# A change to a kernel

A Trainium2 kernel in raw Bass. Each change is traced through the code before it is run; then its result is given, and at the end why.

## The inputs

From the reference program:

~~~python
D_MODEL = 1024
BATCH = 1
SEQ = 512
DEPTH = 1
CHUNK = 64
Q_BLOCK = 128
PLE_DIM = 256
D_MIX = D_MODEL
D_ATTN = D_MIX // 2
D_CONV = D_MIX - D_ATTN
N_HEADS_A = 4
HEAD_DIM_V = D_ATTN // N_HEADS_A
HEAD_DIM_QK = HEAD_DIM_V // 2
CONV_WIDTH = 3
N_IN_PARTS = 8
D_IN = 4 * D_ATTN + 4 * D_CONV
EPS = 1e-6
SUBLN_EPS = 1e-5
N_META = 16
MLA_HEADS = 8
MLA_Q_RANK = 384
MLA_KV_RANK = 256
MLA_NOPE = 128
MLA_ROPE = 64
MLA_V = 128
ROPE_HALF = MLA_ROPE // 2
ROPE_THETA = 10000.0
GLA_HEADS = 4
GLA_DK = D_MODEL // 2
GLA_DV = D_MODEL
GLA_HK = GLA_DK // GLA_HEADS
GLA_HV = GLA_DV // GLA_HEADS
GLA_GATE_RANK = 16
GLA_TAU = 16.0
GLA_CHUNK = 16
PEER_HEADS = 8
PEER_NKEYS = 128
PEER_EXPERTS = PEER_NKEYS * PEER_NKEYS
PEER_QDIM = 256
PEER_HALF = PEER_QDIM // 2
PEER_TOPK = 16
PEER_BLOCK = 16
SPLITS = (MLA_Q_RANK, MLA_KV_RANK, MLA_ROPE, GLA_DK, GLA_DK, GLA_DV, GLA_GATE_RANK, GLA_DV, D_MODEL, D_MODEL)
_drawn_inputs = setup_inputs
def setup_inputs(seed=0):
    out = dict(first_inputs(seed))
    for name, value in second_inputs(seed + 1).items():
        if name != "x":
            out[name + "_2"] = value
    return out
def setup_inputs(seed=0):
    import zlib
    import numpy as np
    out = dict(_drawn_inputs(seed))
    spreads = {}
    factors = {'lambda_k1': 2.709,
     'lambda_q2': 2.903,
     'subln_gain': 3.712,
     'post_norm_gain': 2.822,
     'ple_norm_gain': 4.058,
     'norm_mix_2': 3.971,
     'mla_q_norm_2': 8.0,
     'mla_kv_norm_2': 8.0,
     'qn_nope_2': 8.0,
     'qn_pe_2': 8.0,
     'kn_nope_2': 8.0,
     'kn_pe_2': 8.0,
     'gla_b_a_2': 3.8,
     'gla_norm_2': 22.13,
     'norm_ffn_2': 25.768}
    for name, (base, spread) in spreads.items():
        noise = np.random.default_rng([zlib.crc32(name.encode()), seed]).standard_normal(out[name].shape)
        drawn = base * np.exp(spread * noise) if base else spread * noise
        out[name] = __import__('jax').numpy.asarray(drawn.astype(out[name].dtype))
    for name, factor in factors.items():
        out[name] = (out[name] * factor).astype(out[name].dtype)
    return out
~~~

## The kernel

This version passes the check below. Parts that the changes do not touch are left out, as marked.

~~~python
from contextlib import ExitStack
import numpy as np
import concourse.bass as bass
from concourse import mybir
F32 = mybir.dt.float32
BF16 = mybir.dt.bfloat16
F32R = mybir.dt.float32r
U32 = mybir.dt.uint32
ALU = mybir.AluOpType
ACT = mybir.ActivationFunctionType
AX_X = mybir.AxisListType.X
P = 128
# ... lines 13 to 41 left out
QUADS = T // 4
# ... lines 43 to 50 left out
LEAD = 3
HALVES = 2 * GROUPS
VSLOTS, CSLOTS = 6, 4
def quads_of(g):
    n = g - BEFORE
    return range(QUADS * n // BESIDE, QUADS * (n + 1) // BESIDE) if 0 <= n < BESIDE else range(0)
# ... lines 57 to 65 left out
CONST = {}
_at = 0
for _name, _n in (("ident", P), ("ones", P), ("heads64", P), ("rot", P), ("iota", P), ("dist", T),
# ... lines 69 to 121 left out
def psum_jobs():
# ... lines 123 to 183 left out
    for h in range(HP):
        if h + 1 < HP:
            jobs.append(("pq", h + 1))
        jobs.append(("ps", h))
# ... lines 188 to 208 left out
def build(nc, A):
    ctx = ExitStack()
    with ctx:
        def sb(name, shape, dt=F32):
            return ctx.enter_context(nc.sbuf_tensor(name, shape, dt))
        def sem(name):
            return ctx.enter_context(nc.semaphore(name))
# ... lines 216 to 229 left out
        ps = ctx.enter_context(nc.psum_tensor("ps", [P, 8, 512], F32))
# ... lines 231 to 251 left out
        qT = view(0, 4, T)
        kT = view(2048, 4, T)
        v_tok = view(4096, TT, 512)
        zaT = view(6144, 4, T)
        gT = view(8192, 4, T + 2)
        szT = view(10248, 4, T)
        mixin = view(12296, KD, T)
        FIRST_PARTS = (blocks(16392), blocks(12296))
        MIXIN_PARTS = (blocks(8192), blocks(12296))
        X1_PARTS = (h_lower[:, :, 0:T], blocks(12296))
        X2_PARTS = (blocks(20488), blocks(0))
        X3_PARTS = (blocks(0), blocks(9280))
        O_PARTS = (blocks(16384), blocks(9280))
        MIX_PARTS = (blocks(20480), blocks(4160))
        Q_PARTS = (blocks(16384), blocks(20480))
        probs = view(21512, 6, 512).rearrange("p (s m) k -> p s m k", s=3)
        weights_p = view(18440, 2, 512)
        pT_sb = view(16392, TT, TT, P)
        pin = view(20488, 2, T)
        cT = sqbuf[:, 2112:4160].rearrange("p (a b) -> p a b", a=4)
        mixedT = view(0, KD, T)
        x2_gained = view(0, KD, T)
        x3_gained = view(9280, KD, T)
        eT = view(4096, KD, T)
        sgT = view(8192, KD, T)
        qn = view(0, HM, T)
        qp = view(4096, 4, T)
        kn = view(6144, HM, TM)
        mv = view(10368, TT, 1024)
        mvm = view(14464, 1024)
        ya = qn
        cq = view(15488, 3, T)
        CQ_PARTS = [area_parts[:, at:at + 3 * T].rearrange("p (k t) -> p k t", k=3) for at in (10368, 15488)]
        ckv = view(17024, 2, TM)
        mpt = rt[:, :, :].rearrange("p a b -> p (a b)")[:, 0:TT * T].rearrange("p (i b t) -> p i b t", i=TT, b=TT)
        mptm = view(19584, T)
        mp = sq_hi[:, 0:3 * TM].rearrange("p (a b) -> p a b", a=3)
        kp_wide = [view(24016, TM), view(24544, TM)]
        kp = kp_wide[1]
        rot_tmp = view(19584, 1056)
        gq = sqbuf[:, 0:HG * T].rearrange("p (a b) -> p a b", a=HG)
        gk = view(21376, HG, TM)
        gv = view(15488, TT, 1024)
        gvm = view(20352, 1024)
        oT = view(9280, KD, T)
        la = view(13376, TM)
        bc = [view(13904, TM), view(25040, TM)]
        dec = view(14432, 8)
        gaT = view(23488, TM)
        wl = [view(24528, T), sqbuf[:, 2112:2112 + T]]
        ql = [view(14448, T), sqbuf[:, 2640:2640 + T]]
        kl = [sqbuf[:, 3152:3152 + TM], view(24016, T)]
        attT = sqbuf[:, 3680:3680 + T]
        state = view(8256, TT, HV)
        kdt = view(19584, TT + 1, P)
        qb = view(14976, T)
        mixT = view(4160, KD, T)
        mix_tmp = view(24576, 2, T)
        gate_a = rt[:, :, 0:1024].rearrange("p s (a b) -> p s a b", a=2)
        gate_s = sq_hi[:, 0:2048].rearrange("p (s a b) -> p s a b", s=2, a=2)
        pq = [view(24576, 2, T), view(0, 2, T)]
        sc = view(2048, HP, 2 * TT, P)
        at = 10240
        cand = view(at, TT, NCAND)
        hot_places = [view(at + 448, TT * TOPK, TOPK), view(at + 1472, TT * TOPK, TOPK)]
        topv = view(at + 2496, 2 * TT, TOPK)
        topi = view(at + 2624, 2 * TT, TOPK)
        topi_u = view(at + 2752, 2 * TT, TOPK).bitcast(U32)
        best = view(at + 2880, TT, TOPK)
        bpos_u = view(at + 2944, TT, TOPK).bitcast(U32)
        parts_u = view(at + 3008, 4, TT * TOPK).bitcast(U32)
        parts_f = view(at + 3264, 4, TT * TOPK)
        low_rows = view(at + 3520, TT * TOPK)
        turn_ij = view(at + 3584, 2, TT * TOPK)
        ent = view(at + 3712, TT, 3, P)
# ... lines 327 to 332 stand in the diff
        w_lo = rt[:, :, :].rearrange("p a b -> p (a b)")[:, 3 * T:4 * T]
        w_hi = cst[:, CONST["levels"][0]:CONST["levels"][0] + T // 2].bitcast(BF16)
        stage = view(0, 2, 8192)
        hid_out = [view(20480, EG, T), view(22528, EG, T)]
        h_first = sqbuf_parts[:, 0:KD * T].rearrange("p (k t) -> p k t", k=KD)
        h_rest = h_lower[:, :, 0:T]
        u_raw = [wring[:, WSLOT * n:WSLOT * n + 1024] for n in USLOT]
        u_two = [(wparts[:, WSLOT * n + 1024:WSLOT * n + 2048], wparts[:, WSLOT * n:WSLOT * n + 1024]) for n in USLOT]
        v_at = [(area, area_parts, 4096 * n) for n in range(4)] + [(wring, wparts, 4096 * n) for n in range(2)]
        v_raw = [m[:, at:at + 2048] for m, _, at in v_at]
        v_two = [(p[:, at + 2048:at + 4096].rearrange("p (j d) -> p j d", j=2),
                  p[:, at:at + 2048].rearrange("p (j d) -> p j d", j=2)) for _, p, at in v_at]
        gslot = [view(16384 + 2048 * i, 2048).rearrange("p (n j t) -> p n j t", n=PIECES, j=EG)
                 for i in range(2)]
        rt_flat, rt_flat_parts = [m[:, :, :].rearrange("p a b -> p (a b)") for m in (rt, rt_parts)]
        x_flat, x_flat_parts = [m[:, :, :].rearrange("p k t -> p (k t)") for m in (normed_x, h_lower)]
        coef = [rt_flat[:, 0:1024], rt_flat[:, 1024:2048], x_flat[:, 0:1024], x_flat[:, 1024:2048]]
        dead = CONST["levels"][0]
        c_two = [(cst_parts[:, dead:dead + 1024], rt_flat_parts[:, 0:1024]),
                 (cst_parts[:, dead + 1024:dead + 2048], rt_flat_parts[:, 1024:2048]),
                 (x_flat_parts[:, 2048:3072], x_flat_parts[:, 0:1024]),
                 (x_flat_parts[:, 3072:4096], x_flat_parts[:, 1024:2048])]
        wa2_sb = C("dist")[0:16, :]
        keys_sb = sb("keys_sb", [P, 2, P])
        consts_in = sem("consts_in")
        w_in = [sem(f"w_in{i}") for i in range(NW)]
        first_consts = sem("first_consts")
        x_first = [sem(f"x_first{m}") for m in range(4)]
        w_first = [sem(f"w_first{m}") for m in range(3)] + [w_in[0]]
        first_up = sem("first_up")
        first_low = sem("first_low")
        x_in = sem("x_in")
        p_in = sem("p_in")
        keys_in = sem("keys_in")
        filled = [sem(f"filled{i}") for i in range(NPAIR)]
        emptied = [sem(f"emptied{i}") for i in range(NPAIR)]
        weights_split = sem("weights_split")
        part_rounded = sem("part_rounded")
        query_up = sem("query_up")
        norm_part = sem("norm_part")
        h_rounded_k = sem("h_rounded_k")
        h_ready = sem("h_ready")
        gained = sem("gained")
        gained_up = sem("gained_up")
        gained_low = sem("gained_low")
        pair_made = sem("pair_made")
        pair_rounded = sem("pair_rounded")
        pair_split = sem("pair_split")
        x2_stored = sem("x2_stored")
        x2_in = sem("x2_in")
        squared = sem("squared")
        pair_added = sem("pair_added")
        squares = sem("squares")
        rooted = sem("rooted")
        normed = sem("normed")
        dve_step = sem("dve_step")
        act_step = sem("act_step")
        lam_ready = sem("lam_ready")
        stats_ready = sem("stats_ready")
        exp_done = sem("exp_done")
        probs_ready = sem("probs_ready")
        x2_ready = sem("x2_ready")
        latent_up = sem("latent_up")
        latent_low = sem("latent_low")
        roped = sem("roped")
        kp_doubled = sem("kp_doubled")
        neg_max = sem("neg_max")
        mprobs = sem("mprobs")
        zbias = sem("zbias")
        cumulated = sem("cumulated")
        level_diff = sem("level_diff")
        level_exp = sem("level_exp")
        level_qk = sem("level_qk")
        kd_diff = sem("kd_diff")
        kd_exp = sem("kd_exp")
# ... lines 408 to 413 left out
        hot = sem("hot")
# ... lines 415 to 417 left out
        hot_second = sem("hot_second")
        hot_gates = sem("hot_gates")
        gates_low = sem("gates_low")
        places_copied = sem("places_copied")
        gates_rounded = sem("gates_rounded")
# ... lines 423 to 447 left out
        def pair(key):
            n = JOB[key] % NPAIR
            return ps[:, 2 * n:2 * n + 2, :]
# ... lines 451 to 479 left out
        def spread_out(n):
            return ps[:, 4 + n % 3, :].rearrange("p (t n) -> p t n", t=4)
        block = ctx.enter_context(nc.Block())
        @block.sync
        def _(sp):
# ... lines 485 to 530 left out
            def store_piece(n, part):
                if part == 0:
                    sp.wait_ge(copied, (n + 1) * (QUADS // PIECES))
# ... lines 534 to 559 left out
            for t in range(TILES):
# ... lines 561 to 567 left out
                for n in quads_at(g, j):
                    if (n + 1) % (QUADS // PIECES) == 0:
                        parts += [(n // (QUADS // PIECES), part) for part in range(STORES)]
# ... lines 571 to 577 left out
                if t == TILES - len(USLOT) - 1:
                    sp.wait_ge(stored[1], 8 * PIECES * STORES)
                    sp.wait_ge(spread, QUADS)
                    load_gates(0)
                    sp.wait_ge(hot, QUADS)
# ... lines 583 to 604 left out
        def _(pe):
# ... lines 606 to 1087 left out
                level(h, 4)
                level(h, 5)
                output_quarter(h, 0)
                level(h, 6)
                output_quarter(h, 1)
                level(h, 7)
                output_quarter(h, 2)
                decayed_keys(h)
                output_quarter(h, 3)
                inside_chunks(h)
                state_steps(h)
            for h in (0, 1):
                sums(f"g{h}", ones, [[0, T]])
            from_states(HG - 1)
            project_h(("gg", 0))
            for h in (2, 3):
                sums(f"g{h}", ones, [[0, T]])
            for h in range(1, HG):
                project_h(("gg", h))
            for m in range(4):
                project_h(("tb", m))
                project_parts(("ob", m), O_PARTS, 2)
            for m in range(4):
                project_parts(("w2", m), MIX_PARTS, 3)
            def raw_query(h, pairs):
                key = ("pq", h)
                if pairs[0] == 0:
                    claim(key)
                up, low = split_arrived(f"pq{h}")
                for m in pairs:
                    pe.wait_ge(gained_low, 8 + m + 1)
                    for k in (2 * m, 2 * m + 1):
                        for a in range(2):
                            d = slice(a * P, (a + 1) * P)
                            mm = three(pair(key)[:, a, :], (up[:, k, d], low[:, k, d]),
                                       (X3_PARTS[0][:, k, :], X3_PARTS[1][:, k, :]), k == 0, k == KD - 1)
                if pairs[-1] == 3:
                    fills(mm, key)
            big_sums("ffn", T, (0, 1, 2))
            raw_query(0, (0,))
            big_sums("ffn", T, (3,))
            raw_query(0, (1, 2, 3))
            def query(h):
                if h == 1:
                    raw_query(1, range(4))
                else:
                    project_parts(("pq", h), Q_PARTS, 4, first=h == 2)
            for h in range(HP):
                if h + 1 < HP:
                    query(h + 1)
                key = ("ps", h)
                claim(key)
                when_emptied(pe, ("pq", h))
                for t in range(TT):
                    for a in range(2):
                        n = 2 * t + a
                        mm = pe.matmul(flat(key)[:, n * P:(n + 1) * P], pq[h % 2][:, a, t * P:(t + 1) * P],
                                       keys_sb[:, a, :], start=True, stop=True)
                fills(mm, key)
            def hidden(out, t):
                first, rest = u_two[t % len(USLOT)]
                for k in range(KD):
                    d = slice(k * P, (k + 1) * P)
                    pe.matmul(out, first[:, d], h_first[:, k, :], start=(k == 0), stop=False)
                    mm = pe.matmul(out, rest[:, d], h_rest[:, k, :], start=False, stop=(k == KD - 1))
                return mm
            def pre(g):
                for j in range(EG):
                    t = EG * g + j
                    pe.wait_ge(u_split, t + 1)
                    if g:
                        pe.wait_ge(gelu_done, t - EG + 1)
                    hidden(ps[:, j, :], t).then_inc(pre_done, 1)
                    for quad in quads_at(g, j):
                        spread_quad(quad)
            def spread_quad(n):
# ... lines 1164 to 1170 stand in the diff
                    pe.matmul(spread_out(n)[:, j, :], oneA[:, q, j, :], gateB[:, q, j, 0, :], start=True, stop=False)
                    mm = pe.matmul(spread_out(n)[:, j, :], oneA[:, q, j, :], gateB[:, q, j, 1, :], start=False, stop=True)
                mm.then_inc(spread, 1)
            def turn_entries():
                pe.wait_ge(entries, 1)
                for t in range(TT):
                    for j in range(3):
                        mm = pe.transpose(ps[:, 4 + t, j * P:(j + 1) * P], ent[:, t, j, :], ident)
                    mm.then_inc(turned, 1)
            def combine(n, order):
                pe.wait_ge(v_split, n + 1)
                pe.wait_ge(coef_done, n + 1)
                (v_first, v_rest), (c_first, c_rest) = v_two[n % VSLOTS], c_two[n % CSLOTS]
                for i, m in enumerate(order):
                    if n == 0 and i == 0:
                        pe.wait_ge(copied, QUADS)
                    if n == 0 and i == 4:
                        pe.wait_ge(gelu_done, EG * GROUPS)
                    d = slice(m * P, (m + 1) * P)
                    out = ps[:, m, :]
                    for j in range(2):
                        t = slice(j * T, (j + 1) * T)
                        pe.matmul(out, v_first[:, j, d], c_first[:, t], start=(n == 0 and j == 0), stop=False)
                        mm = pe.matmul(out, v_rest[:, j, d], c_rest[:, t], start=False,
                                       stop=(n == HALVES - 1 and j == 1))
                    if n == HALVES - 1:
                        mm.then_inc(out_done, 1)
                if n < HALVES - 1:
                    mm.then_inc(combined, 1)
            pe.wait_ge(h_split, 1)
            for key in LAST_JOBS:
                when_emptied(pe, key)
            for g in range(BEFORE):
                pre(g)
            turn_entries()
            for g in range(BEFORE, BEFORE + BESIDE):
                pre(g)
            for g in range(BEFORE + BESIDE, GROUPS):
                pre(g)
            combine(0, (4, 5, 6, 7, 0, 1, 2, 3))
            for n in range(1, HALVES):
                combine(n, range(KD))
        @block.scalar
        def _(act):
            steps = [0]
            def link(ins):
                steps[0] += 1
                ins.then_inc(act_step, 1)
                act.wait_ge(act_step, steps[0])
            def copy_out(key, dst, src, func=ACT.Copy, scale=1.0):
                when_filled(act, key)
                empties(act.activation(dst, src, func, scale=scale), key)
            def square(name, dst, src):
                k = NORM[name]
                back = 1 if (NORMS[k][2] or NORMS[k - 1][2]) else 2
                if k >= back:
                    when_filled(act, ("ss", NORMS[k - back][0]))
                act.activation(dst, src, ACT.Square).then_inc(squared, 1)
            def root(name, width, eps="eps"):
                k = NORM[name]
                if k >= 2:
                    act.wait_ge(normed, k - 1)
                when_filled(act, ("ss", name))
                r = rt[:, k % 2, 0:width]
                src = flat(("ss", name))[:, MF if width == TM and name != "mix" else slice(0, width)]
                empties(act.activation(r, src, ACT.Ln, bias=V(eps), scale=1.0 / NORMS[k][1]), ("ss", name))
                when_emptied(act, ("ss", name))
                act.activation(r, r, ACT.Exp, scale=-0.5).then_inc(rooted, 1)
            def square_two(name, m, src, width=T):
                k = NORM[name]
                if m == 0 and k:
                    when_filled(act, ("ss", NORMS[k - 1][0]))
                dst = sqbuf[:, 0:KD * width].rearrange("p (k t) -> p k t", k=KD)[:, 2 * m:2 * m + 2, :]
                act.activation(dst, src, ACT.Square).then_inc(squares, 1)
            def round_gained(turn, m, parts, src):
                act.wait_ge(gained, 4 * turn + m + 1)
# ... lines 1247 to 1453 left out
            def decay_terms(h):
# ... lines 1455 to 1464 left out
                link(act.activation(b, b, ACT.Exp, scale=-1.0))
# ... lines 1466 to 1542 left out
            def query(h):
                if h >= 2:
                    when_filled(act, ("ps", h - 2))
# ... lines 1546 to 1555 left out
            for h in range(HP):
# ... lines 1557 to 1561 left out
                copy_out(("ps", h), sc[:, h].rearrange("p a b -> p (a b)"), flat(("ps", h)))
# ... lines 1563 to 1567 left out
            def gelu(g, j):
# ... lines 1569 to 1571 left out
                act.activation(hid_out[g % 2][:, j, :], ps[:, j, :], ACT.Gelu, scale=float(SCALE)).then_inc(gelu_done, 1)
            def weigh_gates(n):
                q = n % 4
                act.wait_ge(hot_second, n + 1)
                if n >= 4:
                    act.wait_ge(spread, n - 3)
                for i in range(4):
                    t = 4 * n + i
                    ins = act.activation(gateB[:, q, i, 0, :], oneB[:, q, i, :], ACT.Copy, scale=entT[:, 2, t:t + 1])
# ... lines 1581 to 1595 left out
            for t in range(TT):
                act.wait_ge(turned, t + 1)
                act.activation(entT[:, :, t * P:(t + 1) * P],
                               ps[:, 4 + t, 0:3 * P].rearrange("p (a b) -> p a b", a=3), ACT.Copy
                               ).then_inc(turned_copied, 1)
            act.wait_ge(turned_copied, TT)
            act.activation(w_hi, entT[:, 2, :], ACT.Copy).then_inc(gates_rounded, 1)
            act.activation(iota_ps, C("iota"), ACT.Copy).then_inc(places_copied, 1)
            act.wait_ge(gates_split, 1)
            for n in range(LEAD):
                weigh_gates(n)
            for g in range(BEFORE, BEFORE + BESIDE):
                for j in range(EG):
                    gelu(g, j)
                    beside(EG * g + j)
                    for n in quads_at(g, j):
                        if n + LEAD < QUADS:
                            weigh_gates(n + LEAD)
# ... lines 1614 to 1630 left out
        def _(dve):
            steps = [0]
            def link(ins):
                steps[0] += 1
                ins.then_inc(dve_step, 1)
                dve.wait_ge(dve_step, steps[0])
# ... lines 1637 to 1656 left out
            def split_gained(turn, m, parts, src):
                dve.wait_ge(gained_up, 4 * turn + m + 1)
                x = slice(2 * m, 2 * m + 2)
                dve.tensor_tensor(parts[1][:, x, :], src[:, x, :], parts[0][:, x, :], ALU.subtract
# ... lines 1661 to 1668 left out
            link(dve.scalar_tensor_tensor(small[:, 4:5], small[:, 3:4], -LAMBDA_INIT, small[:, 2:3],
                                          ALU.add, ALU.subtract))
# ... lines 1671 to 1674 left out
            def split_norm(turn, name, gain, width, between={}):
                r = inverse(name, width)
                def lower(k):
                    dve.wait_ge(h_rounded_k, KD * turn + k + 1)
                    dve.tensor_tensor(h_lower[:, k, 0:width], normed_x[:, k, 0:width], h_upper[:, k, 0:width],
                                      ALU.subtract).then_inc(h_ready, 1)
# ... lines 1681 to 1689 left out
            def scale_first(g):
                r = rt[:, NORM["n1"] % 2, 0:T].unsqueeze(1).to_broadcast([P, 2, T])
# ... lines 1692 to 1694 left out
            def stats_a(u):
# ... lines 1696 to 1705 left out
                link(dve.tensor_reduce(st[:, 0:2], probs[:, u % 3, :, 0:nk], AX_X, ALU.max))
                dve.tensor_scalar(st[:, 2:4], st[:, 0:2], -SCALE_A, None, ALU.mult).then_inc(stats_ready, 1)
            def combine_a(u):
# ... lines 1709 to 1714 left out
                link(dve.reciprocal(st[:, 6:8], st[:, 4:6]))
                link(dve.tensor_scalar(weights_p[:, u % 2, 0:nk], probs[:, u % 3, 1, 0:nk], st[:, 7:8], small[:, 4:5],
# ... lines 1717 to 1719 left out
            def split_pair(n, parts, k, src):
                dve.wait_ge(pair_rounded, n + 1)
                dve.tensor_tensor(parts[1][:, k:k + 2, :], src[:, k:k + 2, :], parts[0][:, k:k + 2, :],
                                  ALU.subtract).then_inc(pair_split, 1)
            def conv_part(m):
                for a in (2 * m, 2 * m + 1):
                    dst = mixin[:, 4 + a, :]
                    link(dve.tensor_scalar(dst, gT[:, a, 0:T], V("conv", a), None, ALU.mult))
                    link(dve.scalar_tensor_tensor(dst, gT[:, a, 1:T + 1], V("conv", 4 + a), dst, ALU.mult, ALU.add))
                    link(dve.scalar_tensor_tensor(dst, gT[:, a, 2:T + 2], V("conv", 8 + a), dst, ALU.mult, ALU.add))
# ... lines 1730 to 1790 left out
            for m in range(4):
                when_emptied(dve, ("pg", m))
                sg = sgT[:, 2 * m:2 * m + 2, :]
                link(dve.tensor_tensor(sg, sg, eT[:, 2 * m:2 * m + 2, :], ALU.mult))
# ... lines 1795 to 1800 left out
            def scale_latent(c):
                r = rt[:, NORM["mix"] % 2, 0:T]
                when_filled(dve, ("cq", c))
                if c == 0:
                    ins = dve.tensor_tensor(cq[:, 0:2, :], pair(("cq", 0)), r.unsqueeze(1).to_broadcast([P, 2, T]),
# ... lines 1806 to 1817 left out
            dve.tensor_tensor(CQ_PARTS[1], cq, CQ_PARTS[0], ALU.subtract).then_inc(latent_low, 1)
# ... lines 1819 to 1822 left out
            def rope(n, key, dst, turned, cos, sin, tmp):
# ... lines 1824 to 1827 left out
                link(dve.tensor_tensor(dst, dst, cos, ALU.mult))
# ... lines 1829 to 1857 left out
            for g, names in enumerate(PART_GROUPS):
# ... lines 1859 to 1869 left out
                if g == ROTATE_AT - 1:
                    for b in range(2):
                        rope(b + 1, ("rot", b), qp[:, 2 * b:2 * b + 2, :], pair(("rot", b)),
                             C("cos", META, TM).unsqueeze(1).to_broadcast([P, 2, T]),
                             C("sin", META, TM).unsqueeze(1).to_broadcast([P, 2, T]),
                             rot_tmp[:, 0:1024].rearrange("p (a b) -> p a b", a=2))
            copy_values(LAST_VALUES[1])
            def stats_m(u):
# ... lines 1878 to 1882 left out
                link(dve.memset(unit_scores(u)[0:CHUNK, META + nk - CHUNK:META + nk], NEG))
                link(dve.tensor_reduce(st[:, 0:1], unit_scores(u), AX_X, ALU.max))
# ... lines 1885 to 1887 left out
            def probs_m(u):
# ... lines 1889 to 1891 left out
                link(dve.reciprocal(st[:, 3:4], st[:, 2:3]))
# ... lines 1893 to 1899 left out
            def level_difference(h, n):
                s = LEVELS[n - 1]
                b = bc[h % 2][:, 0:T].rearrange("p (b x) -> p b x", x=2 * s)
                mid = b[:, :, s - 1:s].to_broadcast([P, T // (2 * s), 2 * s])
                dve.tensor_tensor(wl[n % 2].rearrange("p (b x) -> p b x", x=2 * s), b, mid,
                                  ALU.subtract).then_inc(level_diff, 1)
            att = attT.rearrange("p (c t) -> p c t", c=TT)
            def mask(n):
                return C("levels", n * P, (n + 1) * P).unsqueeze(1).to_broadcast([P, TT, P])
# ... lines 1909 to 1920 left out
            def cumulate(h):
                b = bc[h % 2]
                dve.wait_ge(zbias, h + 1)
                link(dve.scalar_tensor_tensor(la, la, 0.0, b, ALU.min, ALU.subtract))
# ... lines 1925 to 1933 left out
            for h in range(HG):
# ... lines 1935 to 1952 left out
                dve.tensor_tensor(kl[0][:, 0:T].rearrange("p (c t) -> p c t", c=TT),
                                  b4[:, :, P - 1:P].to_broadcast([P, TT, P]), b4, ALU.subtract)
                dve.tensor_tensor(kl[0][:, T:TM], b[:, TM - 1:TM].to_broadcast([P, META]), b[:, T:TM],
                                  ALU.subtract).then_inc(kd_diff, 1)
# ... lines 1957 to 1969 left out
                link(dve.tensor_copy(state[:, 0, :], flat(key)[:, 0:HV]))
                for c in range(1, TT):
                    ins = dve.scalar_tensor_tensor(state[:, c, :], state[:, c - 1, :], dec[:, c - 1:c],
                                                   flat(key)[:, c * HV:(c + 1) * HV], ALU.mult, ALU.add)
                    if c < TT - 1:
                        link(ins)
# ... lines 1976 to 2008 left out
            def scale_query(h):
                key = ("pq", h)
                when_filled(dve, key)
                empties(dve.tensor_tensor(pq[h], pair(key), r.unsqueeze(1).to_broadcast([P, 2, T]), ALU.mult), key)
# ... lines 2013 to 2022 left out
            iota16 = C("iota", 0, TOPK)
            n_ent = TT * TOPK
            def best16(vals, index, src, n):
                for part in (slice(0, 8), slice(8, 16)):
                    for f in range(n):
                        ins = dve.max(vals[:, f, part], src[:, f, :])
                    link(ins)
                    for f in range(n):
                        ins = dve.max_index(index[:, f, part], vals[:, f, part], src[:, f, :])
                    link(ins)
                    if part.start == 0:
                        for f in range(n):
                            ins = dve.match_replace(src[:, f, :], vals[:, f, part], src[:, f, :], -3.0e38)
                        link(ins)
            def sum_places(h):
                heads = slice(h * TOPK, (h + 1) * TOPK)
                for a in range(2):
                    dve.wait_ge(places_weighed, 2 * h + a + 1)
                    ins = dve.tensor_reduce(ent[:, :, a, heads],
                                            hot_places[a].rearrange("p (t k) n -> p t k n", t=TT), AX_X, ALU.add)
                link(ins)
            for h in range(HP):
                when_emptied(dve, ("ps", h))
                best16(topv, topi_u, sc[:, h], 2 * TT)
                if h == 0:
                    dve.wait_ge(h_rounded, 1)
                    dve.scalar_tensor_tensor(h_rest, h_first, float(SCALE - 1), hs, ALU.mult, ALU.subtract
                                             ).then_inc(h_split, 1)
                else:
                    sum_places(h - 1)
                v4 = topv.rearrange("p (t a) k -> p t a k", a=2)
                for lo, hi, at, n in ((0, 4, 0, TOPK), (4, TOPK, CA, 4)):
                    ins = dve.tensor_tensor(cand[:, :, at:at + (hi - lo) * n].rearrange("p t (a b) -> p t a b", b=n),
                                            v4[:, :, 0, lo:hi].unsqueeze(3).to_broadcast([P, TT, hi - lo, n]),
                                            v4[:, :, 1, 0:n].unsqueeze(2).to_broadcast([P, TT, hi - lo, n]), ALU.add)
                link(ins)
                best16(best, bpos_u, cand, TT)
                heads = slice(h * TOPK, (h + 1) * TOPK)
                ins = dve.tensor_tensor(ent[:, :, 2, heads], best, best[:, :, 0:1].to_broadcast([P, TT, TOPK]),
                                        ALU.subtract)
                if h == HP - 1:
                    ins.then_inc(soft_diff, 1)
                pos = bpos_u.rearrange("p t k -> p (t k)")
                for n, (by, op) in enumerate(((4, ALU.logical_shift_right), (15, ALU.bitwise_and),
                                              (2, ALU.logical_shift_right), (3, ALU.bitwise_and))):
                    dve.tensor_scalar(parts_u[:, n, :], pos, by, None, op)
                link(dve.tensor_copy(topi, topi_u))
                link(dve.tensor_copy(parts_f, parts_u))
                dve.tensor_scalar(low_rows, parts_f[:, 0, :], float(CA // TOPK), None, ALU.is_ge)
                dve.tensor_tensor(turn_ij[:, 1, :], parts_f[:, 3, :], parts_f[:, 1, :], ALU.subtract)
                link(dve.scalar_tensor_tensor(turn_ij[:, 0, :], parts_f[:, 2, :], float(4 - CA // 4),
                                              parts_f[:, 0, :], ALU.add, ALU.subtract))
                link(dve.tensor_tensor(turn_ij, turn_ij, low_rows.unsqueeze(1).to_broadcast([P, 2, n_ent]), ALU.mult))
                link(dve.tensor_tensor(turn_ij, turn_ij, parts_f[:, 0:2, :], ALU.add))
                for a in range(2):
                    dve.tensor_tensor(hot_places[a], turn_ij[:, a, :].unsqueeze(2).to_broadcast([P, n_ent, TOPK]),
                                      iota16.unsqueeze(1).to_broadcast([P, n_ent, TOPK]),
                                      ALU.is_equal).then_inc(places_hot, 1)
            sum_places(HP - 1)
            dve.wait_ge(soft_exp, 1)
            for t in range(TT):
                e3 = ent[:, t, 2, :].rearrange("p (h k) -> p h k", h=HP)
                ins = dve.tensor_reduce(bsum[:, t, :], e3, AX_X, ALU.add)
            link(ins)
            link(dve.reciprocal(bsum, bsum))
            for t in range(TT):
                e3 = ent[:, t, 2, :].rearrange("p (h k) -> p h k", h=HP)
                ins = dve.tensor_tensor(e3, e3, bsum[:, t, :].unsqueeze(2).to_broadcast([P, HP, TOPK]), ALU.mult)
            ins.then_inc(entries, 1)
            def one_hots(n):
                q = n % 4
                tokens = slice(4 * n, 4 * n + 4)
                def across(key):
                    return entT[:, key, tokens].unsqueeze(2).to_broadcast([P, 4, P])
                iota = iota_ps.unsqueeze(1).to_broadcast([P, 4, P])
                if n >= 4:
# ... lines 2099 to 2105 stand in the diff
                    dve.wait_ge(stored[piece % 2], 16 * STORES * (piece // 2))
                dst = stage[:, piece % 2, :].rearrange("p (j t) -> p j t", t=HALF)
                dve.wait_ge(spread, n + 1)
                dve.tensor_copy(dst[:, :, 4 * i:4 * i + 4], spread_out(n).rearrange("p t n -> p n t")).then_inc(copied, 1)
            def split_v(n):
                dve.wait_ge(v_rounded, n + 1)
                first, rest = [m.rearrange("p j d -> p (j d)") for m in v_two[n % VSLOTS]]
                dve.scalar_tensor_tensor(rest, first, KEPT * TWO, v_raw[n % VSLOTS], ALU.mult, ALU.subtract
                                         ).then_inc(v_split, 1)
            def multiply_coefs(n):
                g = n // 2
                dve.wait_ge(g_in[g % 2], 16 * (g // 2 + 1))
                dve.wait_ge(hid_in[n % CSLOTS], 16 * (n // CSLOTS + 1))
                for j in range(2):
                    c = coef[n % CSLOTS][:, j * T:(j + 1) * T].rearrange("p (n t) -> p n t", t=HALF)
                    ins = dve.tensor_tensor(c, c, gslot[g % 2][:, :, 2 * (n % 2) + j, :], ALU.mult)
                ins.then_inc(coef_mult, 1)
            def split_coefs(n):
                dve.wait_ge(coef_rounded, n + 1)
                first, rest = c_two[n % CSLOTS]
                dve.scalar_tensor_tensor(rest, first, KEPT, coef[n % CSLOTS], ALU.mult, ALU.subtract
                                         ).then_inc(coef_done, 1)
            dve.wait_ge(turned_copied, TT)
# ... lines 2129 to 2134 stand in the diff
                if n + LEAD < QUADS:
                    one_hots(n + LEAD)
                add_quad(n)
            split_v(0)
            split_v(1)
            multiply_coefs(0)
            multiply_coefs(1)
            split_coefs(0)
            split_coefs(1)
            split_v(2)
            split_v(3)
            for n in range(2, HALVES):
                multiply_coefs(n)
                if n >= CSLOTS:
                    split_v(n)
                split_coefs(n)
            for m in range(KD):
                dve.wait_ge(out_done, m + 1)
                x = resid[:, m, 0:T]
                dve.scalar_tensor_tensor(x, ps[:, m, :], 1.0 / TWO_SUM, x, ALU.mult, ALU.add).then_inc(added, 1)
        @block.gpsimd
        def _(pool):
            pool.wait_ge(first_consts, 32)
            def split_group(i):
                name = SPLIT[i]
                g = WN[name]
                _, k, n, _ = WEIGHTS[g]
                pool.wait_ge(w_in[g % NW], 16 * (g // NW + 1))
                if i >= NU:
                    when_filled(pool, last_job(SPLIT[i - NU]))
                up, low = W_parts(name)
                step = min(k, max(1, PIECE // n))
                parts = [slice(a, a + step) for a in range(0, k, step)]
                if i >= len(SPLIT) - 2:
                    pool.wait_ge(query_up, i + 3 - len(SPLIT))
                else:
                    for d in parts:
                        ins = nc.gpsimd.tensor_copy(up[:, d, :], W(name)[:, d, :])
                    ins.then_inc(part_rounded, 1)
                    pool.wait_ge(part_rounded, i + 1)
                for d in parts:
                    ins = nc.gpsimd.tensor_tensor(low[:, d, :], W(name)[:, d, :], up[:, d, :], ALU.subtract)
                ins.then_inc(weights_split, 1)
            def lower_first(i):
                name = SPLIT[i]
                up, low = W_parts(name)
                for m in range(4):
                    k = slice(2 * m, 2 * m + 2)
                    if i == 0 and m < 3:
                        pool.wait_ge(first_up, m + 1)
                        pool.wait_ge(w_first[m], 16)
                    elif m in (0, 3):
                        pool.wait_ge(part_rounded, i + 1)
                        pool.wait_ge(w_in[WN[name]], 16)
                    ins = nc.gpsimd.tensor_tensor(low[:, k, :], W(name)[:, k, :], up[:, k, :], ALU.subtract)
                    if i == 0 and m < 3:
                        ins.then_inc(first_low, 1)
                ins.then_inc(weights_split, 1)
            lower_first(0)
            lower_first(1)
            for i in range(2, len(SPLIT) - 2):
                split_group(i)
            def weigh_places(h):
                i4 = topi.rearrange("p (t a) k -> p t a k", a=2)
                for a in range(2):
                    pool.wait_ge(places_hot, 2 * h + a + 1)
                    places = hot_places[a].rearrange("p (t k) n -> p t k n", t=TT)
                    nc.gpsimd.tensor_tensor(places, places, i4[:, :, a, :].unsqueeze(2)
                                            .to_broadcast([P, TT, TOPK, TOPK]), ALU.mult).then_inc(places_weighed, 1)
            def split_u(t):
                pool.wait_ge(u_rounded, t + 1)
                first, rest = u_two[t % len(USLOT)]
                for a in range(0, 1024, PIECE):
                    ins = nc.gpsimd.tensor_tensor(rest[:, a:a + PIECE], first[:, a:a + PIECE],
                                                  u_raw[t % len(USLOT)][:, a:a + PIECE], ALU.subtract)
                ins.then_inc(u_split, 1)
            split = 0
            for h in range(HP):
                if h == 1:
                    split_group(len(SPLIT) - 1)
                if h in (1, 2):
                    for split in range(2 * h - 2, 2 * h):
                        split_u(split)
                weigh_places(h)
                if h == 0:
                    split_group(len(SPLIT) - 2)
                if h >= 2:
                    for split in range(split + 1, split + 8):
                        split_u(split)
            def low_gates(n):
                pool.wait_ge(hot_second, n + 1)
                if n >= 4:
                    pool.wait_ge(spread, n - 3)
                w = w_lo[:, 4 * n:4 * n + 4].unsqueeze(2).to_broadcast([P, 4, P])
                nc.gpsimd.tensor_tensor(gateB[:, n % 4, :, 1, :], oneB[:, n % 4], w, ALU.mult).then_inc(gates_low, 1)
            for t in range(split + 1, TILES + 4):
                if t < TILES:
                    split_u(t)
                if t == EG * BEFORE + 3:
                    pool.wait_ge(gates_split, 1)
# ... lines 2235 to 2241 stand in the diff
        eng.wait_ge(s, value)
def tables():
    c = np.zeros((P, NCONST), np.float32)
    def put(name, m):
        at, n = CONST[name]
        c[:, at:at + n] = m
    r = np.arange(P)
    put("ident", np.eye(P))
    put("ones", 1.0)
    put("heads64", (r[:, None] // 64 == r[None, :] // 64))
    rot = np.zeros((P, P), np.float32)
    for m in range(P):
        low = m % ROPE < ROPE // 2
        rot[m + 32 if low else m - 32, m] = -1.0 if low else 1.0
    put("rot", rot)
    put("iota", r[None, :])
    col = np.arange(T)
    at = T - P + r[:, None]
    seen = col[None, :] // CHUNK <= at // CHUNK
    put("dist", np.where(seen, np.abs(at - col[None, :]), 1e30))
    j, i = r[:, None], r[None, :]
    levels = [j == i]
    for s in LEVELS:
        levels.append((j // (2 * s) == i // (2 * s)) & (j % (2 * s) < s) & (i % (2 * s) >= s))
    put("levels", np.concatenate(levels, 1))
    reset = np.ones(TM)
    reset[0::P] = 0.0
    put("reset", reset[None, :])
    half = ROPE // 2
    inv = (np.float32(10000.0) ** (-np.arange(half, dtype=np.float32) / np.float32(half))).astype(np.float32)
    pos = np.arange(TM).astype(np.float32)
    ang = (inv[r % half][:, None] * pos[None, :]).astype(np.float32)
    put("cos", np.cos(ang))
    put("sin", np.sin(ang))
    return c
def kernel(**inputs):
    import concourse.bacc as _bacc
    from concourse.bass_utils import run_bass_kernel_spmd as _run
    x = {n: np.asarray(a) for n, a in inputs.items()}
    f = np.float32
    def cols(a):
        return np.asarray(a).reshape(-1, P).T
    def feature_major(a):
        return np.ascontiguousarray(a.T.reshape(-1, P, a.shape[0]).transpose(1, 0, 2))
    vecs = np.zeros((P, NVEC), f)
    def put(name, m):
        at, n = VEC[name]
        vecs[:m.shape[0], at:at + n] = m
    put("pre", cols(x["pre_norm_gain"][0]))
    put("mix", cols(x["norm_mix_2"][0]))
    put("subln", cols(x["subln_gain"][0]))
    put("conv", x["conv_w"][0].reshape(3, 4, P).transpose(2, 0, 1).reshape(P, 12))
    put("post", cols(x["post_norm_gain"][0]))
    put("ple", cols(x["ple_norm_gain"][0]))
    put("qnorm", cols(x["mla_q_norm_2"][0]))
    put("kvnorm", cols(x["mla_kv_norm_2"][0]))
    put("qn", cols(x["qn_nope_2"][0]))
    put("kn", cols(x["kn_nope_2"][0]))
    put("qp", np.concatenate([x["qn_pe_2"][0], x["qn_pe_2"][0]])[:, None])
    put("kp", np.concatenate([x["kn_pe_2"][0], x["kn_pe_2"][0]])[:, None])
    put("ba", cols(x["gla_b_a_2"][0]))
    put("gnorm", cols(x["gla_norm_2"][0]))
    put("ffn", cols(x["norm_ffn_2"][0]))
    put("lam", np.stack([x["lambda_q1"][0], x["lambda_q2"][0], x["lambda_k1"][0], x["lambda_k2"][0]], 1))
    put("eps", np.full((P, 1), EPS, f))
    put("subeps", np.full((P, 1), SUBLN_EPS, f))
    w1, w2 = x["w_in"][0], x["w_in_2"][0]
    part = {}
    def cut(name, m, width=256):
        for n in range(m.shape[1] // width):
            part[f"{name}{n}"] = m[:, n * width:(n + 1) * width]
    for n, g in enumerate(("q", "k", "v", "za", "b", "c", "u", "zc")):
        cut(g, w1[:, n * 512:(n + 1) * 512])
    at = 0
    two = {}
    for g, n in (("cq", 384), ("ckv", 256), ("kpe", 64), ("gq", 512), ("gk", 512), ("gv", 1024), ("ga", 16),
# ... lines 2318 to 2347 left out
    A, ins = {}, {}
# ... lines 2349 to 2358 left out
~~~

## The check

Each version is built for the chip and then run in the instruction-level simulator with its race detector on. The run must end, and the outputs must be finite and agree with the reference within bounds. A version can fail by a data race, a semaphore race, a deadlock, NaN or inf, wrong values, a read of memory that it has not written, or a refusal by the build. The simulator fills memory that was never written with NaN and refuses most reads of bytes that still belong to an earlier tile.

## Change 1, to the kernel above

~~~diff
--- before.py
+++ after.py
@@ -327,6 +327,7 @@
         bsum = view(at + 5248, TT, HP)
         entT = rt[:, :, :].rearrange("p a b -> p (a b)")[:, 0:3 * T].rearrange("p (a b) -> p a b", a=3)
         iota_ps = ps[:, 7, 0:P]
+        w_lo_ps = ps[:, 7, P:2 * P]
         hot_ring = view(16384, 4096).bitcast(BF16).rearrange("p (z q t n) -> p z q t n", z=4, q=4, t=4)
         oneA, oneB = hot_ring[:, 0], hot_ring[:, 1]
         gateB = view(18432, 2048).bitcast(BF16).rearrange("p (q t z n) -> p q t z n", q=4, t=4, z=2)
@@ -1164,7 +1165,8 @@
                 q = n % 4
                 pe.wait_ge(hot, n + 1)
                 pe.wait_ge(hot_gates, n + 1)
-                pe.wait_ge(gates_low, n + 1)
+                if q < 3:
+                    pe.wait_ge(gates_low, 3 * (n // 4) + q + 1)
                 if n >= 3:
                     pe.wait_ge(copied, n - 2)
                 for j in range(4):
@@ -2099,7 +2101,12 @@
                     dve.wait_ge(spread, n - 3)
                     dve.wait_ge(hot_gates, n - 3)
                 dve.tensor_tensor(oneB[:, q], iota, across(1), ALU.is_equal).then_inc(hot_second, 1)
-                dve.tensor_tensor(oneA[:, q], iota, across(0), ALU.is_equal).then_inc(hot, 1)
+                ins = dve.tensor_tensor(oneA[:, q], iota, across(0), ALU.is_equal)
+                if q == 3:
+                    dve.wait_ge(hot_second, n + 1)
+                    ins = dve.tensor_tensor(gateB[:, q, :, 1, :], oneB[:, q],
+                                            w_lo_ps[:, n - 3:n + 1].unsqueeze(2).to_broadcast([P, 4, P]), ALU.mult)
+                ins.then_inc(hot, 1)
             def add_quad(n):
                 piece, i = n // (QUADS // PIECES), n % (QUADS // PIECES)
                 if i == 0 and piece >= 2:
@@ -2129,6 +2136,8 @@
             dve.wait_ge(gates_rounded, 1)
             dve.tensor_tensor(w_lo, entT[:, 2, :], w_hi, ALU.subtract).then_inc(gates_split, 1)
             dve.wait_ge(places_copied, 1)
+            fourth = [w.rearrange("p (m x) -> p m x", x=16)[:, :, 12:16] for w in (entT[:, 2, :], w_hi)]
+            link(dve.tensor_tensor(w_lo_ps.rearrange("p (m x) -> p m x", x=4), *fourth, ALU.subtract))
             for n in range(LEAD):
                 one_hots(n)
             for n in range(QUADS):
@@ -2235,7 +2244,7 @@
                     for n in range(LEAD):
                         low_gates(n)
                 for n in quads_at((t - 4) // EG, (t - 4) % EG):
-                    if n + LEAD < QUADS:
+                    if n + LEAD < QUADS and (n + LEAD) % 4 < 3:
                         low_gates(n + LEAD)
 def at_least(eng, s, value):
     if not isinstance(value, int) or value > 0:
~~~

### Trace

**Step 1. The diff, hunk by hunk.**
- Hunk 1 adds `w_lo_ps = ps[:, 7, P:2 * P]`: bank 7, columns 128 to 255, fp32.
- Hunk 2, PE `spread_quad`: the `gates_low` wait becomes conditional on `q < 3`, with value `3 * (n // 4) + q + 1`.
- Hunk 3, DVE `one_hots`: for q == 3 it adds a wait on `hot_second` and a product into `gateB[:, 3, :, 1, :]`. The `hot` increment moves to the last instruction.
- Hunk 4, DVE prologue: one linked subtraction fills `w_lo_ps` from `entT[:, 2, :]` and `w_hi`.
- Hunk 5, Pool: `low_gates(n + LEAD)` is skipped where (n + 3) % 4 is 3.

**Step 2. Do the shapes and indices of `w_lo_ps` agree?**
T is 512, so QUADS is 128. `entT[:, 2, :]` is [P, 512]. `w_hi` is 256 fp32 columns bitcast to 512 bf16. Split with x=16, each gives 32 groups; `[:, :, 12:16]` makes [P, 32, 4]. The output, 128 columns with x=4, is [P, 32, 4] too.
Group m holds tokens 16m+12 to 16m+15, in columns 4m to 4m+3. Quad n = 4m+3 covers tokens 4n to 4n+3, which is 16m+12 to 16m+15, and it reads `w_lo_ps[:, n - 3:n + 1]`, which is columns 4m to 4m+3.
- n=3 reads columns 0:4, for tokens 12 to 15.
- n=67 (m=16) reads columns 64:68, for tokens 268 to 271.
- n=127 reads columns 124:128, for tokens 508 to 511.
The values are the same difference that `w_lo` holds at those tokens, so the low gate is the same number.

**Step 3. Are the new operands legal?**
The subtraction has two SBUF inputs on partitions from 0 and writes 4-byte elements to PSUM. The narrow-write hazard in the Trainium skill's PSUM page needs a 1- or 2-byte output, and this output is fp32.
The product reads `oneB[:, q]` from SBUF and `w_lo_ps` from PSUM, so it has one PSUM tensor input; the same page says that a second one would be read as zeros. Its output is bf16 in SBUF, [P, 4, 128] with a token step of 256, and the broadcast operand is [P, 4, 1] spread to [P, 4, P]. The shapes match. No input pair starts in different quadrants.

**Step 4. Is bank 7 free when DVE writes and reads it?**
PE transposes write `ps[:, 4 + t, ...]`, so bank 7 columns 0 to 383 at t=3, which includes the new columns. ACT copies them out and increments `turned_copied`; DVE waits `dve.wait_ge(turned_copied, TT)`. ACT then writes `iota_ps` in bank 7, and DVE waits `dve.wait_ge(places_copied, 1)` before the new subtraction. The write therefore follows both users of the bank, not merely of the bytes.
Later users: `spread_out` has banks 4 + n % 3, so 4 to 6. `hidden` writes `ps[:, j, :]` for j below EG; the new columns would be hit only if j reached 7. EG's definition is left out, but `u`/`gelu` groups of EG tiles beside spread banks starting at 4 need EG at most 4, and `if n == 0 and i == 4` in `combine` assigns banks 0 to 3 to the gelu side. `combine` reaches bank 7 only after `pe.wait_ge(copied, QUADS)`. The 128th `copied` comes from DVE after `one_hots(127)` in its own order. ACT's gelu reads banks 0 to 3. The bank is held by DVE alone throughout.

**Step 5. Are `w_lo_ps` inputs ready, and is the result visible?**
`entT` is complete by `turned_copied` TT. `w_hi` is complete by `dve.wait_ge(gates_rounded, 1)`, above the hunk. The write is wrapped in `link`, which increments `dve_step` and waits for it, so the read at n=3 sees finished data. Same-engine read-after-write needs a wait or an explicit drain, and a wait is present. `fourth` is a two-element list unpacked before `ALU.subtract`, so the argument order is dst, a, b, op.

**Step 6. Does the q == 3 product see finished `oneB`?**
`oneB[:, q]` increments `hot_second` once per quad; after quad n the total is n+1. `dve.wait_ge(hot_second, n + 1)` is met only by that instruction's completion. No printed line increments this semaphore elsewhere. The wait can always be met, since its producer is already issued on the same queue.

**Step 7. Does `hot` still cover `oneA`?**
At q == 3, `oneA` no longer carries an increment; the product after it does. Is `oneA` complete when `hot` reaches n+1? Both run on DVE in that order, and the PSUM page calls the VectorE queue strict FIFO, with an engine-attached increment firing at completion. The page on the Vector engine describes the flush before a following op, with stale reads only for a consumer lacking a semaphore; here the consumer waits on a later DVE completion. `best16` rests on the same signal: only the last `dve.max` of a loop is linked, and the next op reads all of them. `hot` rises by exactly one per quad, 128 in total, so `sp.wait_ge(hot, QUADS)` is met.

**Step 8. Do the `gates_low` counts match?**
Pool issues n = 0, 1, 2, then skips 3, then 4, 5, 6, skips 7, and so on to 126.
- n=0 waits 1, n=2 waits 3, n=3 waits nothing.
- n=4 waits 4, and Pool's fourth increment is for quad 4.
- n=66 waits 3·16+2+1 = 51; increments through 66 number 48+3 = 51.
- n=126 waits 96; the total is 32·3 = 96.
The count closes. A left-out line waiting for `gates_low` at QUADS would hang, but none is printed; what is printed at the end of the ring is `spread` and `hot`.

**Step 9. Can slot 3 of `gateB` or `oneB` be overwritten too early?**
At n=7, DVE waits `spread` ≥ 4, so PE has finished quad 3's reads of `oneA[3]` and `gateB[3]`, and `hot_gates` ≥ 4, so ACT has finished reading `oneB[3]`. DVE's own read of `oneB[3]` at n=3 is before `hot` 4, which PE awaited before `spread` 4. The Pool no longer reads slot 3. ACT writes z=0 and DVE writes z=1, disjoint bytes. For q < 3, the overwrite of `oneB` at n+4 waits `spread` n+1, which implies that quad's `gates_low`.

**Step 10. Is there a cycle?**
DVE at `one_hots(3)` waits only on itself. At `one_hots(7)` (n=4 in the loop) it needs `spread` 4. PE's quad 3 needs `hot` 4, `hot_gates` 4 and `copied` 1; quad 0's copy comes in `add_quad(0)`, issued earlier on DVE. Slot 3 has lost its Pool dependency, and no new one on another engine was made. At the end, n=127 needs `spread` 124; `add_quad(123)` was issued just before.

**Step 11. Is the reuse of these places after the ring still ordered?**
`load_gates(0)` follows `sp.wait_ge(spread, QUADS)`. That implies `hot` 128 (the last product, reading `oneB[3]`) and `gates_low` 96 (the last Pool read of `w_lo`). The new read of `w_hi` comes long before `c_two` reuses that place, as `coef_rounded` depends on later DVE work.

**Step 12. Weighing.**
No fault was found. The riskiest new access is the DVE read of `w_lo_ps` in bank 7, with its fill over old transpose output. `places_copied` and `link` close the start, and `pe.wait_ge(copied, QUADS)` closes the end. The residual risk is a left-out consumer of `gates_low` with the old count. The forecast is that the version passes.

Verdict before the run: it passes the check (chance of passing: 90 in 100).

### Result

The version passed the check.

## Why change 1 passed

A near version failed with a data race:

~~~text
PsumBankConflict: PSUM bank conflict (core 0): DVE WRITE(ps) and the earlier Activation WRITE(ps) both use PSUM bank 7, partitions 0-31, and nothing orders them: the earlier instruction is Activation instruction #596 and engine DVE is only synchronized with Activation instructions through #595.
Prior Instruction I-13430 : ACT Activation out=[dt.float32@ps_set+3584:[[4096, 128], [1, 128]]] in=[dt.float32@cst_set+512:[[3760, 128], [1, 128]], 0, 1, 0] func=ActivationFunctionType.Copy  update:S[places_copied]++1
[cut]
~~~

From that version to this one:

~~~diff
--- before.py
+++ after.py
@@ -2135,8 +2135,8 @@
             dve.wait_ge(turned_copied, TT)
             dve.wait_ge(gates_rounded, 1)
+            dve.tensor_tensor(w_lo, entT[:, 2, :], w_hi, ALU.subtract).then_inc(gates_split, 1)
+            dve.wait_ge(places_copied, 1)
             fourth = [w.rearrange("p (m x) -> p m x", x=16)[:, :, 12:16] for w in (entT[:, 2, :], w_hi)]
             link(dve.tensor_tensor(w_lo_ps.rearrange("p (m x) -> p m x", x=4), *fourth, ALU.subtract))
-            dve.tensor_tensor(w_lo, entT[:, 2, :], w_hi, ALU.subtract).then_inc(gates_split, 1)
-            dve.wait_ge(places_copied, 1)
             for n in range(LEAD):
                 one_hots(n)
~~~

The easiest break is bank 7. `iota_ps` is `ps[:, 7, 0:P]` and the new `w_lo_ps` is `ps[:, 7, P:2 * P]`: different columns, one bank. ACT fills the first with an `ACT.Copy` that increments `places_copied`, and DVE fills the second. Here `dve.wait_ge(places_copied, 1)` stands before the DVE fill, so the ACT write has completed.

In the near version the fill came before that wait. DVE had waited only for `turned_copied` and `gates_rounded`. The message says DVE was synchronized with Activation instructions through #595, while the earlier writer is #596, which updates `places_copied` and writes at offset 3584 = 7 × 512, the start of bank 7. The DVE instruction is cut from the message, but the first line calls it a DVE write to `ps` in bank 7, and the `w_lo_ps` fill is the only DVE write to `ps` in the lines of the diff shown.

The deciding rule, from the PSUM page and the message, is that two engines' accesses to one bank and quadrant must be ordered, even on disjoint columns. By that page an unordered pair can raise `PSUM_COLLISION` and lose writes on a chip; that is not run here.

After the fill, `link` orders the later DVE read. The altered `gates_low` waits also agree with Pool's 96 increments, and `spread` guards the reuse of ring slots.

The trace in hindsight. Step 4 decided it: it placed the DVE fill after `places_copied` and judged by bank, not by bytes, which is exactly what the near version lacks. Recounted: 32 groups of 4 tokens, `gates_low` 51 at n=66 and 96 at n=126, `spread` 4 before n=7. Step 4 inferred that EG is at most 4 from the spread banks, which start at 4, and from `combine`, and step 8 left open an unseen waiter on the old `gates_low` total; the pass shows no such hang in the simulator. Step 11 rested partly on left-out lines for `coef_rounded`. Chip behaviour of the passing version is not run.

To carry over. When a change puts a new tile into spare columns of a PSUM bank, check that every other engine's access to that bank and quadrant, not just to those columns, is ordered with the new write.
